# A change to a kernel

A Trainium2 kernel in raw Bass. Each change is traced through the code before it is run; then its result is given, and at the end why.

## The inputs

From the reference program:

~~~python
D_MODEL = 1024
BATCH = 1
SEQ = 256
DEPTH = 2
N_A_LAYERS = DEPTH // 2
N_B_LAYERS = DEPTH - N_A_LAYERS
D_FF = ((8 * D_MODEL // 3) + 127) // 128 * 128
CONV_WIDTH = 31
HEAD_DIM = 128
N_HEADS = D_MODEL // HEAD_DIM
MOBA_BLOCK = 256
MOBA_TOPK = 3
Q_CHUNK = 32
RMS_EPS = 1e-6
LN_EPS = 1e-5
MACARON_WEIGHT = 0.5
NEG_INF = -1e30
GRID_W = 64
NORM_EPS = 1e-6
NA_HEADS = 8
NA_HEAD_DIM = 64
NA_WIDTH = NA_HEADS * NA_HEAD_DIM
NA_KH_MAX = 8
NA_KW = 16
SSD_D_INNER = D_MODEL
SSD_HEAD_DIM = 64
SSD_HEADS = SSD_D_INNER // SSD_HEAD_DIM
SSD_GROUPS = 4
SSD_STATE = 128
SSD_CONV = 4
SSD_CHUNK = 128
SSD_CONV_DIM = SSD_D_INNER + 2 * SSD_GROUPS * SSD_STATE
DT_MIN = 0.001
DT_MAX = 0.1
EVEN_SPLITS = [NA_WIDTH, 2 * NA_WIDTH, 3 * NA_WIDTH,
               3 * NA_WIDTH + SSD_D_INNER,
               3 * NA_WIDTH + SSD_D_INNER + SSD_CONV_DIM]
EVEN_IN_WIDTH = 3 * NA_WIDTH + SSD_D_INNER + SSD_CONV_DIM + 2 * SSD_HEADS
EVEN_MIX_WIDTH = NA_WIDTH + SSD_D_INNER
def setup_inputs(seed=0):
    out = dict(first_inputs(seed))
    for name, value in second_inputs(seed + 1).items():
        if name != "x":
            out[name + "_2"] = value
    return out
def setup_inputs(seed=0):
    import zlib
    import numpy as np
    out = dict(_drawn_inputs(seed))
    spreads = {}
    factors = {'ffn_norm_post': 3.133,
     'kv_norm': 3.862,
     'even_mix_norm_2': 4.556,
     'na_q_norm_2': 8.0,
     'na_k_norm_2': 8.0,
     'na_rel_bias_2': 8.0,
     'ssd_conv_b_2': 8.0,
     'ssd_D_2': 200.0,
     'ssd_out_norm_2': 6.736,
     'odd_mix_norm_2': 8.0,
     'gqa_q_norm_2': 8.0,
     'gqa_k_norm_2': 8.0,
     'ffn_norm_2': 5.234}
    for name, (base, spread) in spreads.items():
        noise = np.random.default_rng([zlib.crc32(name.encode()), seed]).standard_normal(out[name].shape)
        drawn = base * np.exp(spread * noise) if base else spread * noise
        out[name] = __import__('jax').numpy.asarray(drawn.astype(out[name].dtype))
    for name, factor in factors.items():
        out[name] = (out[name] * factor).astype(out[name].dtype)
    return out
~~~

## The kernel

This version passes the check below. Parts that the changes do not touch are left out, as marked.

~~~python
from contextlib import ExitStack
import numpy as np
import concourse.bass as bass
from concourse import mybir
F32 = mybir.dt.float32
F32R = mybir.dt.float32r
ACT = mybir.ActivationFunctionType
ALU = mybir.AluOpType
AX = mybir.AxisListType
D = 1024
FF = 2816
NJ = FF // 256
RAW = 7
HALVED = 4
RING = 5
# ... lines 16 to 83 left out
def pack_stream(i):
# ... lines 85 to 89 left out
    def rows(w, r0):
        out.append(w[r0:r0 + 256].reshape(2, 128, 1024).transpose(1, 0, 2).reshape(128, 2048))
# ... lines 92 to 149 left out
STAGES = ("a", "conv", "b", "c", "attn", "d", "even", "e", "odd", "f")
PIECES = {"a": 33, "conv": 12, "b": 33, "c": 33, "attn": 16, "d": 33, "even": 24, "e": 33, "odd": 10, "f": 33}
FIRST = {s: sum(PIECES[q] for q in STAGES[:n]) for n, s in enumerate(STAGES)}
N_PIECES = sum(PIECES.values())
ENTRY = {"a": "pre00", "conv": "mixpre0", "b": "pre01", "c": "pre10", "attn": "kv", "d": "pre11", "even": "evenmix",
         "e": "ffn0", "odd": "oddmix", "f": "ffn1"}
AFTER = {s: ENTRY[q] for s, q in zip(STAGES, STAGES[1:])}
POST = {"a": "post00", "conv": "mixpost0", "b": "post01", "c": "post10", "attn": "mixpost1", "d": "post11"}
HALF = ("a", "b", "c", "d")
# ... lines 159 to 165 stand in the diff
    return 0 < j < NJ - 2
def pair_bank(j, t):
# ... lines 168 to 176 left out
class Steps:
    def __init__(self, sem):
        self.sem, self.n, self.at = sem, 0, {}
    def __call__(self, *step, by=1):
        self.n += by
        assert self.at.setdefault(step, self.n) == self.n, step
# ... lines 183 to 188 left out
class Waits:
    def __init__(self, engine):
        self.engine, self.seen = engine, {}
    def wait_ge(self, steps, *step):
        if isinstance(self.engine, Silent):
            return
        n = steps.at[step]
        if self.seen.get(steps, 0) < n:
            self.engine.wait_ge(steps.sem, n)
            self.seen[steps] = n
# ... lines 199 to 203 left out
def build(nc, x_in, w_in, rows_in, small_in, cols_in, bias_in, taps_in, rpb_in, cst_in, out):
    ctx = ExitStack()
    with ctx:
        def sb(name, shape, dt=F32, stack=ctx):
            return stack.enter_context(nc.sbuf_tensor(name, shape, dt))
        every = []
        def steps(name):
            every.append(Steps(ctx.enter_context(nc.semaphore("s_" + name))))
            return every[-1]
        ps = ctx.enter_context(nc.psum_tensor("ps", [128, 4096], F32))
        def bank(b, n=1):
            return ps[:, 512 * b:512 * (b + n)]
        sb("gap0", [128, 224])
        with ExitStack() as same:
            raw = sb("raw", [128, RAW, 2048], F32, same)
        wl = sb("wl", [128, RAW, 2048], F32R)
        wh = sb("wh", [128, RING, 2048], F32R)
# ... lines 221 to 333 left out
        with ExitStack() as ph:
            od = Room()
            od.qg = sb("qg", [128, 2, D], F32, ph)
# ... lines 337 to 346 left out
            rooms["odd"] = attention_room("g", ph)
        with ExitStack() as ph:
            rooms["f"] = ffn_room("f", ph)
        hi, lo, lo_pool = steps("hi"), steps("lo"), steps("lo_pool")
# ... lines 351 to 355 left out
        squared, act_hi, silu, hT_hi = steps("squared"), steps("act_hi"), steps("silu"), steps("hT_hi")
        kept, exped, copied = steps("kept"), steps("exped"), steps("copied")
        act_lo, hT_lo, scaled, added, product = steps("act_lo"), steps("hT_lo"), steps("scaled"), steps("added"), steps("product")
        peaked, weighed, convolved, roped, made = steps("peaked"), steps("weighed"), steps("convolved"), steps("roped"), steps("made")
        mean, rstd, pooled = steps("mean"), steps("rstd"), steps("pooled")
        landed = [steps(f"landed{n}") for n in range(RAW)]
# ... lines 362 to 369 left out
        def split_of(p):
            return (lo_pool, p) if (p,) in lo_pool.at else (lo, p)
        def hi_part(p, k):
            return wh[:, p % RING, :].rearrange("p (k n) -> p k n", k=k)
        def lo_part(p, k):
            return wl[:, p % RAW, :].rearrange("p (k n) -> p k n", k=k)
# ... lines 376 to 382 left out
        def M_of(u, r):
            return ev.xc[:, 4 * (u % 2) + 2 * r:4 * (u % 2) + 2 * r + 2, :].rearrange("p c (u n) -> p (c u) n", u=2)
# ... lines 385 to 391 stand in the diff
            return 6 if i == 7 else 7
        def gqa_root(h):
            a = 2 * (h % 8)
            return stat(("r", "qg", h // 8), 16)[:, a:a + 2]
# ... lines 396 to 415 left out
        def spectrum_of(n):
            return n // 2, slice(512 * (n % 2), 512 * (n % 2) + 512)
# ... lines 418 to 420 left out
        class Ring:
            def __init__(self, split):
                self.split, self.next = split, 0
            def room(self, done):
                return self.next < min(done + RING, N_PIECES)
            def fill(self, most, done):
                while most and self.room(done):
                    self.need(self.next + 1)
                    most -= 1
# ... lines 430 to 433 left out
        def tensor_program(pe, on):
            emptied = {}
            def clear(*banks):
                for b in banks:
                    for s in emptied.pop(b, ()):
# ... lines 439 to 449 left out
            def project(name, p, t, b, emptied_by, act=(xTh, xTl), bias=None, mid=None, late=None):
                on.wait_ge(act_lo, name, t, 0)
                clear(b)
                emptied[b] = [emptied_by]
                if bias is not None:
                    mm(bank(b), ones2[:, :], bias, True, False)
                for half in range(2):
                    if p + half < HALVED or p + half in LO_HALVED:
                        on.wait_ge(lo, p + half, "half")
                    else:
                        on.wait_ge(*split_of(p + half))
                    H, L = hi_part(p + half, 4), lo_part(p + half, 4)
                    for k in range(4):
                        kk = 4 * half + k
                        if k == 2 and (p + half < HALVED or p + half in LO_HALVED):
                            on.wait_ge(lo, p + half)
# ... lines 466 to 471 left out
                    if t == 1:
                        m.then_inc(*multiplied(p + half))
                    elif half == 1:
                        m.then_inc(*projected(p))
                    if half == 0 and mid:
                        mid()
            def project_t(name, p, act, b0, emptied_by, mid=None):
                on.wait_ge(act_lo, name, 0, 1)
                on.wait_ge(act_lo, name, 1, 1)
                on.wait_ge(*split_of(p))
                on.wait_ge(*split_of(p + 1))
# ... lines 483 to 500 left out
            def down(stage, p, t, lhs, first, last, emptied_by, mid=None):
                on.wait_ge(*split_of(p))
# ... lines 503 to 531 left out
                def turn(j, ts):
                    b = turn_bank(j, ts[0])
                    clear(b)
                    for t in ts:
                        on.wait_ge(product, f, j, t)
                    for ft in range(2):
                        for t in ts:
                            m = pe.transpose(bank(b)[:, 256 * ft + 128 * t:256 * ft + 128 * t + 128],
                                             r.hb[:, j % 2, t, 128 * ft:128 * ft + 128], ident[:, :])
                    m.then_inc(*turned(f, j, ts[0]))
                    emptied[b] = [(hT_lo, f, j, ts[0])]
# ... lines 543 to 579 left out
            def conv():
# ... lines 581 to 646 left out
                for t in range(2):
                    for q in range(4):
# ... lines 649 to 655 left out
                        on.wait_ge(*split_of(p))
# ... lines 657 to 676 left out
                def scores(i):
                    s = 2 * i
                    clear(s, s + 1)
                    on.wait_ge(copied, "qT", i // 2, i % 2)
                    on.wait_ge(copied, "kT", i // 2, i % 2)
                    for t in range(2):
                        n = 128 * (t + 1)
                        for hh in range(2):
                            h = 2 * i + hh
                            m = mm(bank(s + hh)[:, 256 * t:256 * t + n], at.qT[:, h, 128 * t:128 * t + 128], at.kT[:, h, 0:n], True, True)
                    m.then_inc(*scored("moba", i))
                    emptied[s] = emptied[s + 1] = [(weighed, "moba", i, 1)]
                def turn(i):
                    on.wait_ge(made, "moba", i)
                    for kk in range(2):
                        b = moba_turn(i) + kk
                        clear(b)
                        for hh in range(2):
                            for t in range(kk, 2):
                                m = pe.transpose(bank(b)[:, 256 * hh + 128 * t:256 * hh + 128 * t + 128],
                                                 r.sc[:, i % 3, t, hh, 128 * kk:128 * kk + 128], ident[:, :])
                        m.then_inc(*turned("moba", i, kk))
                        emptied[b] = [(copied, "moba", i, kk)]
# ... lines 700 to 744 left out
            def even():
# ... lines 746 to 834 left out
                def scores(i):
                    clear(6, 7)
                    on.wait_ge(copied, "qk", 1, 1)
                    on.wait_ge(copied, "win")
                    for hh in range(2):
                        mm(bank(6 + hh), ev.trir[:, 0, :], spread(ev.winr[:, :], 1, 8), True, False)
                    for t in range(2):
                        for hh in range(2):
                            u = slice(64 * hh, 64 * hh + 64)
                            m = mm(bank(6 + hh)[:, 256 * t:256 * t + 256], ev.qTn[u, i, 128 * t:128 * t + 128], ev.kTn[u, i, :], False, t == 1)
                    m.then_inc(*scored("hood", i))
                    emptied[6] = emptied[7] = [(weighed, "hood", i, 1)]
                def turn(i, kk):
                    on.wait_ge(made, "hood", i)
                    b = hood_bank(i, kk)
                    clear(b)
                    for hh in range(2):
                        for t in range(2):
                            m = pe.transpose(bank(b)[:, 256 * hh + 128 * t:256 * hh + 128 * t + 128],
                                             hood_P(i)[:, t, hh, 128 * kk:128 * kk + 128], ident[:, :])
                    m.then_inc(*turned("hood", i, kk))
                    emptied[b] = [(copied, "hood", i, kk)]
                def values(i):
                    clear(5)
                    for kk in range(2):
                        on.wait_ge(copied, "hood", i, kk)
                        for hh in range(2):
                            h = 2 * i + hh
                            m = mm(bank(5)[64 * hh:64 * hh + 64, 0:256], ev.vn[:, kk, 64 * h:64 * h + 64], hood_PT(i)[:, kk, hh, :], kk == 0, kk == 1)
                    m.then_inc(*valued("hood", i))
                    emptied[5] = [(act_lo, "ohood", i)]
# ... lines 866 to 881 left out
                emptied[2] = [(copied, "dtT")]
# ... lines 883 to 888 left out
                emptied[3] = [(made, "dt")]
# ... lines 890 to 950 left out
            def odd():
                p0 = FIRST["odd"]
                r = rooms["odd"]
                def kv_part(t):
                    project("oddmix", p0, t, 2 * t, (copied, "vg", t))
                def q_part(t, late=None):
                    project("oddmix", p0 + 2, t, 1 + 2 * t, (roped, "qg", 0, t), late=late)
                def kv_turn(t):
                    on.wait_ge(roped, "kg", t)
                    clear(6 + t)
                    transposes(6 + t, [od.kd[:, t, k, :, :].rearrange("p a d -> p (a d)") for k in range(4)]).then_inc(*flipped("kg", t))
                    emptied[6 + t] = [(copied, "kTg", t)]
                def q_turn(j, t):
                    on.wait_ge(roped, "qg", j, t)
                    b = gqa_turn_bank(j, t)
                    clear(b)
                    transposes(b, [od.qg[:, t, 512 * j + 128 * k:512 * j + 128 * k + 128] for k in range(4)]).then_inc(*flipped("qg", j, t))
# ... lines 968 to 977 stand in the diff
                        m = mm3(bank(t), xTh[:, kk, t, :], xTl[:, kk, t, :], H[:, k, :], L[:, k, :], kk == 0, kk == 7)
                    if t and n % 2:
# ... lines 980 to 982 left out
                def scores(i):
                    on.wait_ge(copied, "kTg", 1)
                    on.wait_ge(copied, "qTg", i // 4, 1)
                    clear(4, 5)
                    for t in range(2):
                        for hh in range(2):
                            u = slice(64 * hh, 64 * hh + 64)
                            m = mm(bank(4 + hh)[:, 256 * t:256 * t + 256], od.qTg[u, i, 128 * t:128 * t + 128], od.kTg[u, i // 2, :], True, True)
                    m.then_inc(*scored("gqa", i))
                    emptied[4], emptied[5] = [(exped, "gqa", i, 0)], [(exped, "gqa", i, 1)]
                def turn(i, kk):
                    on.wait_ge(made, "gqa", i)
                    b = gqa_bank(i, kk)
                    clear(b)
                    for hh in range(2):
                        for t in range(2):
                            m = pe.transpose(bank(b)[:, 256 * hh + 128 * t:256 * hh + 128 * t + 128],
                                             r.sc[:, i % 3, t, hh, 128 * kk:128 * kk + 128], ident[:, :])
                    m.then_inc(*turned("gqa", i, kk))
                    emptied[b] = [(copied, "gqa", i, kk)]
                def values(i):
                    b = gqa_out(i)
                    clear(b)
                    for kk in range(2):
                        on.wait_ge(copied, "gqa", i, kk)
                        for hh in range(2):
                            m = mm(bank(b)[64 * hh:64 * hh + 64, 0:256], od.vg[:, kk, 64 * (i // 2):64 * (i // 2) + 64],
                                   r.PT[:, i % 2, kk, hh, :], kk == 0, kk == 1)
                    m.then_inc(*valued("gqa", i))
                    emptied[b] = [(act_lo, "ogqa", i)]
# ... lines 1013 to 1019 stand in the diff
                    for half in range(2):
                        u = slice(512 * half, 512 * half + 512)
                        m = mm3(bank(2 * t + half), xTh[:, i, t, :], xTl[:, i, t, :], H[:, k, u], L[:, k, u], i == 0, i == 7)
                    if t == 1 and k == 1:
                        m.then_inc(*multiplied(p))
                    elif i == 7:
                        m.then_inc(*tail("odd"))
                    if i == 7:
                        emptied[2 * t] = emptied[2 * t + 1] = [post_step("odd", t)]
# ... lines 1029 to 1056 left out
                turn(2, 0)
                out(0, 0)
                turn(2, 1)
# ... lines 1060 to 1068 stand in the diff
                out(4, 1)
                values(6)
                turn(7, 0)
# ... lines 1072 to 1078 left out
                turn_in(AFTER["odd"], 0)
                out(7, 1)
            on.wait_ge(pooled, "still")
            still = wh[:, RING - 1, :]
# ... lines 1083 to 1095 left out
            odd()
# ... lines 1097 to 1100 left out
        def tmp_free(stage, t):
            before = [q for q in STAGES[:STAGES.index(stage)] if q in POST]
            if t:
                return (squared, AFTER[stage], 0) if AFTER[stage] in LATE else (added, stage, 0)
            return (squared, ENTRY[stage], 1) if ENTRY[stage] in LATE else (added, before[-1], 1)
        def summed(stage, t):
            return (multiplied, FIRST[stage] + PIECES[stage] - 1) if t else (tail, stage)
        def filled(p, t):
            return (multiplied, p + 1) if t else (projected, p)
        def input_free(stage):
            return {"conv": (multiplied, FIRST["conv"] + 11), "attn": (multiplied, FIRST["attn"] + 15),
                    "even": (multiplied, FIRST["even"] + 23), "odd": (multiplied, FIRST["odd"] + 9)}.get(
                stage, (multiplied, ffn_cols(stage, NJ - 1) + 1) if stage in rooms else None)
        def scalar_program(act, on):
            begun = []
            def split_half(p, n):
                u, step = slice(1024 * n, 1024 * n + 1024), (p,) if n else (p, "half")
                on.wait_ge((landed if n else half_landed)[p], p)
                act.activation(wh[:, p, u], raw[:, p, u], ACT.Copy).then_inc(*hi(*step))
                begun.append((p, n))
            def split(p):
                if p < HALVED:
                    for n in range(2):
                        if (p, n) not in begun:
                            split_half(p, n)
                    return
                on.wait_ge(landed[p % RAW], p)
                if p >= RING:
                    on.wait_ge(*used(p - RING))
                act.activation(wh[:, p % RING, :], raw[:, p % RAW, :], ACT.Copy).then_inc(*hi(p))
            ring = Ring(split)
            def norm_stat(name, stage, t):
# ... lines 1133 to 1138 left out
                if name in LATE and t:
                    on.wait_ge(squared, name, 0)
                act.activation(tmp[:, :] if name in LATE else xn[:, t, :], x[:, t, :], ACT.Square, accum_out=stat(("pre", name, t))).then_inc(*squared(name, t))
            def post_stat(stage, t):
# ... lines 1143 to 1145 left out
                act.activation(tmp[:, :], bank(2 * t, 2), ACT.Square, accum_out=stat(("post", stage, t))).then_inc(*squared("post", stage, t))
# ... lines 1147 to 1178 left out
            def ffn(f, free, beside=None):
                r, name, p0 = rooms[f], ENTRY[f], FIRST[f]
                def gate(j, t):
                    on.wait_ge(*filled(ffn_cols(f, j), t))
# ... lines 1183 to 1188 left out
                def turn(j, ts):
                    b = turn_bank(j, ts[0])
                    on.wait_ge(turned, f, j, ts[0])
                    if j >= 2:
                        on.wait_ge(multiplied, ffn_rows(f, j - 2))
                    u = slice(ts[0], ts[-1] + 1)
                    src = bank(b).rearrange("p (f t n) -> p f t n", f=2, t=2)[:, :, u, :]
                    act.activation(r.hTh[:, j % 2, :, u, :], src, ACT.Copy).then_inc(*hT_hi(f, j, ts[0]))
# ... lines 1197 to 1239 left out
            def conv():
                p0 = FIRST["conv"]
                def glu(j, t):
                    on.wait_ge(*filled(p0 + 2 * j, t))
# ... lines 1244 to 1330 left out
            def attn():
                p0 = FIRST["attn"]
                r = rooms["attn"]
                def v_part(j, t):
                    on.wait_ge(*filled(p0 + 2 * j, t))
                    act.activation(at.vv[:, t, 512 * j:512 * j + 512], bank(pair_bank(j, t)), ACT.Copy).then_inc(*copied("vv", j, t))
                def heads(what, p, dst, j, b0, n, scale):
# ... lines 1338 to 1342 left out
                def scores(i):
                    for t in range(2):
                        a = 12 * (i % 3) + 6 * t
                        P = r.sc[:, i % 3, t, :, 0:128 * (t + 1)]
                        on.wait_ge(peaked, "moba", i, t)
                        for hh in range(2):
                            e = act.activation(P[:, hh, :], P[:, hh, :], ACT.Exp, bias=r.sm[:, a + hh:a + hh + 1], accum_out=r.sm[:, a + 2 + hh:a + 3 + hh])
                        e.then_inc(*exped("moba", i, t))
                def turn(i):
                    for kk in range(2):
                        on.wait_ge(turned, "moba", i, kk)
                        if i >= 2:
                            on.wait_ge(valued, "moba", i - 2)
                        act.activation(r.PT[:, i % 2, kk, :, 128 * kk:256], halves(moba_turn(i) + kk, 2)[:, :, 128 * kk:256], ACT.Copy).then_inc(*copied("moba", i, kk))
                def values(i):
                    on.wait_ge(valued, "moba", i)
                    on.wait_ge(*used(p0 + 6))
                    act.activation(xTh[:, 2 * i:2 * i + 2, :, :], bank(moba_out(i)).rearrange("p (h t n) -> p h t n", h=2, t=2), ACT.Copy).then_inc(*act_hi("omoba", i))
# ... lines 1361 to 1409 left out
            def head_stat(dst, src, n, *name):
                act.activation(dst, src.rearrange("p (h d) -> p h d", d=64), ACT.Square).then_inc(*squared(*name))
            def even():
# ... lines 1413 to 1416 left out
                def z_part(j, t):
                    on.wait_ge(*filled(p0 + 2 * j, t))
# ... lines 1419 to 1469 left out
                def qk_stat(j, t):
                    on.wait_ge(*filled(p0 + 12 + 2 * j, t))
# ... lines 1472 to 1492 left out
                def v_part(t):
                    on.wait_ge(*filled(p0 + 16, t))
                    act.activation(ev.vn[:, t, :], bank(6 + t), ACT.Copy).then_inc(*copied("vn", t))
                def group_squares(l):
# ... lines 1497 to 1500 left out
                    a.then_inc(*squared("ssd", l))
# ... lines 1502 to 1506 left out
                def scores(i):
                    P, a = hood_P(i), 12 * (i % 3)
                    for t in range(2):
                        on.wait_ge(peaked, "hood", i, t)
                        for hh in range(2):
                            n = a + 6 * t + hh
                            e = act.activation(P[:, t, hh, :], P[:, t, hh, :], ACT.Exp, bias=ev.sm[:, n:n + 1], accum_out=ev.sm[:, n + 2:n + 3])
                        e.then_inc(*exped("hood", i, t))
                def turn(i, kk):
                    on.wait_ge(turned, "hood", i, kk)
                    if i >= 2:
                        on.wait_ge(valued, "hood", i - 2)
                    else:
                        on.wait_ge(weighed, "ssd", 7)
                        on.wait_ge(formed, "off", 1)
                    act.activation(hood_PT(i)[:, kk, :, :], halves(hood_bank(i, kk), 2), ACT.Copy).then_inc(*copied("hood", i, kk))
                def values(i):
                    on.wait_ge(valued, "hood", i)
                    on.wait_ge(squared, "ssd", 1)
                    act.activation(ev.oTh[:, i, :, :], bank(5)[:, 0:256].rearrange("p (t n) -> p t n", t=2), ACT.Copy).then_inc(*act_hi("ohood", i))
# ... lines 1527 to 1639 left out
            def odd():
                p0 = FIRST["odd"]
                r = rooms["odd"]
                def kv_stat(t):
                    on.wait_ge(*filled(p0, t))
# ... lines 1645 to 1650 left out
                    act.activation(od.kTg[:, :, 128 * t:128 * t + 128], halves(6 + t), ACT.Copy).then_inc(*copied("kTg", t))
                def q_stat(j, t):
                    n = 2 * j + t
# ... lines 1654 to 1665 stand in the diff
                            on.wait_ge(turned, "gqa", i - 3, 1)
                        for t in range(2):
                            e = act.activation(r.sc[:, i % 3, t, hh, :], bank(4 + hh)[:, 256 * t:256 * t + 256], ACT.Exp,
                                               bias=r.sm[:, a + t:a + t + 1], scale=rr[:, t:t + 1], accum_out=r.sm[:, a + 2 + t:a + 3 + t])
                        e.then_inc(*exped("gqa", i, hh))
                def turn(i, kk):
                    on.wait_ge(turned, "gqa", i, kk)
                    if i >= 2:
                        on.wait_ge(valued, "gqa", i - 2)
                    act.activation(r.PT[:, i % 2, kk, :, :], halves(gqa_bank(i, kk), 2), ACT.Copy).then_inc(*copied("gqa", i, kk))
                def values(i):
                    on.wait_ge(valued, "gqa", i)
                    on.wait_ge(multiplied, p0 + 5)
                    act.activation(xTh[:, i, :, :], bank(gqa_out(i))[:, 0:256].rearrange("p (t n) -> p t n", t=2), ACT.Copy).then_inc(*act_hi("ogqa", i))
# ... lines 1680 to 1685 left out
                q_stat(0, 0)
# ... lines 1687 to 1689 left out
                q_stat(0, 1)
                v_copy(1)
                ring.need(p0 + 6)
                k_copy(0)
                k_copy(1)
                q_turn(0, 0)
# ... lines 1696 to 1709 stand in the diff
                q_turn(1, 1)
                values(1)
                turn(2, 0)
                scores(3)
# ... lines 1714 to 1722 stand in the diff
                turn(7, 0)
                turn(7, 1)
                values(7)
                seam("odd", 0, p0 + 8)
                turn_in(AFTER["odd"], 0, free=(tail, "odd"))
                ring.fill(1, p0 + 9)
                seam("odd", 1, p0 + 10)
# ... lines 1730 to 1739 left out
            ffn("b", (multiplied, FIRST["conv"] + 11))
            ffn("c", input_free("b"))
            attn()
            ffn("d", (multiplied, FIRST["attn"] + 15))
            even()
            ffn("e", (multiplied, FIRST["even"] + 23))
            odd()
            ffn("f", (multiplied, FIRST["odd"] + 9))
        def vector_program(dve, on):
            TT, TS, STT = dve.tensor_tensor, dve.tensor_scalar, dve.scalar_tensor_tensor
            begun = []
            def split_half(p, n):
                u, step = slice(1024 * n, 1024 * n + 1024), (p,) if n else (p, "half")
# ... lines 1753 to 1758 stand in the diff
                        if (p, n) not in begun:
                            split_half(p, n)
                    return
# ... lines 1762 to 1769 stand in the diff
            def pre_scale(name, stage, t, of=None):
                if name not in LATE:
# ... lines 1772 to 1798 left out
            def turn_in(name, t, dst=(xTh, xTl)):
                for b in range(2):
                    on.wait_ge(act_hi, name, t, b)
                    u = slice(4 * b, 4 * b + 4)
                    TT(dst[1][:, u, t, :], halves(6 + b), dst[0][:, u, t, :].bitcast(F32), ALU.subtract).then_inc(*act_lo(name, t, b))
# ... lines 1804 to 1812 left out
            def tables(j):
                if j == 2:
                    on.wait_ge(copied, "dft")
                    TT(cv.dfl[:, :], cv.df[:, :], cv.dfh[:, :].bitcast(F32), ALU.subtract).then_inc(*made("dft"))
                    on.wait_ge(copied, "taps")
                    TT(cv.tl[:, :], cv.taps[:, :], cv.th[:, :].bitcast(F32), ALU.subtract).then_inc(*made("taps"))
                i = j - 2
                if i < 8:
                    row, both = bias_row_of(i), cv.bhl[0:2, 512 * i:512 * i + 512]
                    on.wait_ge(copied, "bias", i)
                    TT(row, row, both.bitcast(F32), ALU.subtract).then_inc(*made("bias_lo", i))
# ... lines 1824 to 1827 left out
            def ffn(f, beside=None):
                r, name, p0 = rooms[f], ENTRY[f], FIRST[f]
# ... lines 1830 to 1832 left out
                def turn(j, ts):
                    u = slice(ts[0], ts[-1] + 1)
                    src = bank(turn_bank(j, ts[0])).rearrange("p (f t n) -> p f t n", f=2, t=2)[:, :, u, :]
                    on.wait_ge(hT_hi, f, j, ts[0])
                    TT(r.hTl[:, j % 2, :, u, :], src, r.hTh[:, j % 2, :, u, :].bitcast(F32), ALU.subtract).then_inc(*hT_lo(f, j, ts[0]))
# ... lines 1838 to 1841 left out
                def gather(j):
                    on.wait_ge(hT_hi, f, j, 0)
                    TT(by_quarters(r.hTl, j), came(r, j), by_quarters(r.hTh, j).bitcast(F32), ALU.subtract).then_inc(*hT_lo(f, j, 0))
# ... lines 1845 to 1858 left out
                for j in range(2, NJ - 1):
                    p = ffn_cols(f, j)
# ... lines 1861 to 1891 left out
            def conv():
# ... lines 1893 to 1897 left out
                def u_lo(j, t):
                    on.wait_ge(act_hi, "u", j, t)
                    TT(cv.ul[:, j % 2, t, :], cv.u[:, j % 2, t, :], cv.uh[:, j % 2, t, :].bitcast(F32), ALU.subtract).then_inc(*act_lo("u", j, t))
# ... lines 1901 to 1916 left out
                def y_lo(j, w):
                    on.wait_ge(act_hi, "y", j, w)
                    TT(cv.yl[:, w, :, :], cv.y[:, w, :, :], cv.yh[:, w, :, :].bitcast(F32), ALU.subtract).then_inc(*act_lo("y", j, w))
# ... lines 1920 to 1927 left out
                def normal(t):
                    on.wait_ge(made, "mv", t)
                    on.wait_ge(rstd, "ln", t)
                    for b in range(2):
                        u = cv.ya[:, t, 512 * b:512 * b + 512]
                        TS(u, u, stat(("mv", t), 2)[:, 0:1], stat(("r", "ln", t)), ALU.subtract, ALU.mult).then_inc(*kept("ya", t, b))
                def begin(t, b):
# ... lines 1935 to 1937 left out
                    TT(xTl[:, v, t, :], u, xTh[:, v, t, :].bitcast(F32), ALU.subtract).then_inc(*act_lo("convout", t, b))
# ... lines 1939 to 2003 left out
            def attn():
# ... lines 2005 to 2030 left out
                def values(i):
                    on.wait_ge(act_hi, "omoba", i)
                    d = slice(2 * i, 2 * i + 2)
                    TT(xTl[:, d, :, :], bank(moba_out(i)).rearrange("p (h t n) -> p h t n", h=2, t=2), xTh[:, d, :, :].bitcast(F32), ALU.subtract).then_inc(*act_lo("omoba", i))
# ... lines 2035 to 2071 left out
            def head_sum(dst, n, *name):
                on.wait_ge(squared, *name)
# ... lines 2074 to 2077 left out
            def even():
# ... lines 2079 to 2084 left out
                def heads(ap):
# ... lines 2086 to 2103 left out
                def steps_middle():
# ... lines 2105 to 2107 left out
                    STT(d[5], d[3], -1.0, d[2], ALU.add, ALU.subtract).then_inc(*made("off"))
# ... lines 2109 to 2111 left out
                def steps_end():
                    on.wait_ge(made, "off_by")
                    on.wait_ge(copied, "ln")
                    TT(d[4], d[4], d[5], ALU.subtract).then_inc(*made("log"))
                    on.wait_ge(made, "log")
                    STT(d[0], d[0], 0.0, d[4], ALU.max, ALU.add).then_inc(*made("step"))
                    on.wait_ge(made, "step")
# ... lines 2119 to 2162 left out
                def entering(l):
                    on.wait_ge(copied, "xs", 1 - l, 1)
                    on.wait_ge(made, "dte")
                    TT(xe_of(l).rearrange("p (h d) -> p h d", d=64), heads(xn[:, 1 - l, :]), spread(ev.dte[:, l, :], 2, 64), ALU.mult).then_inc(*made("xe", l))
# ... lines 2167 to 2173 left out
                def crossed(l):
# ... lines 2175 to 2177 left out
                    TT(heads(tmp[:, :]), heads(bank(0, 2)), spread(ev.dec[:, 1 - l, :], 2, 64), ALU.mult).then_inc(*product("off", l))
                def skipped(l):
                    Dk = small[:, SMALL["dskip"][0]:SMALL["dskip"][0] + 16]
                    on.wait_ge(copied, "xs", l, 1)
                    if l:
                        on.wait_ge(made, "ssd_sum", 0)
                    TT(heads(ev.sk[:, :]), heads(xn[:, l, :]), spread(Dk, 2, 64), ALU.mult).then_inc(*made("xk", l))
                    on.wait_ge(made, "xk", l)
                    on.wait_ge(product, "off", l)
                    TT(ev.sk[:, :], ev.sk[:, :], tmp[:, :], ALU.add).then_inc(*made("ssd_skip", l))
# ... lines 2188 to 2205 left out
                def turn_ssd(l):
                    for b in range(2):
                        on.wait_ge(act_hi, "ssd", l, b)
                        u = slice(4 * b, 4 * b + 4)
                        TT(xTl[:, u, l, :], halves((2 if l else 6) + b), xTh[:, u, l, :].bitcast(F32), ALU.subtract).then_inc(*act_lo("ssd", l, b))
# ... lines 2211 to 2238 left out
                def values(i):
                    on.wait_ge(act_hi, "ohood", i)
                    TT(ev.oTl[:, i, :, :], bank(5)[:, 0:256].rearrange("p (t n) -> p t n", t=2), ev.oTh[:, i, :, :].bitcast(F32), ALU.subtract).then_inc(*act_lo("ohood", i))
# ... lines 2242 to 2244 left out
                TT(ev.wdl[:, :, :], wd, ev.wdh[:, :, :].bitcast(F32), ALU.subtract).then_inc(*made("wd"))
# ... lines 2246 to 2296 left out
                skipped(0)
                gated(0)
                weigh(4)
                ring.fill(1, p0 + 16)
# ... lines 2301 to 2313 stand in the diff
                normed(1)
                divide(1)
                scores(2)
                turn_ssd(1)
# ... lines 2318 to 2326 stand in the diff
                values(2)
                values(3)
                ring.fill(1, p0 + 21)
# ... lines 2330 to 2334 left out
            def odd():
                p0 = FIRST["odd"]
                r = rooms["odd"]
# ... lines 2338 to 2349 left out
                def rope(m, src, n, t, dst, *name):
# ... lines 2351 to 2353 left out
                    if before:
                        on.wait_ge(roped, *before[-1])
                    before.append(name)
# ... lines 2357 to 2361 left out
                    v.then_inc(*roped(*name))
# ... lines 2363 to 2365 left out
                def k_rope(t):
                    dst = od.kg[:, t, :].rearrange("p (h d) -> p h d", d=64)
                    head_scale(dst, bank(2 * t)[:, 0:256], 4, "kg", t)
                    on.wait_ge(made, "kg", t)
# ... lines 2370 to 2376 stand in the diff
                    head_sum(od.sq[:, :].rearrange("p (h d) -> p h d", d=64), 8, "qg", j, t)
                def scores(i):
                    on.wait_ge(scored, "gqa", i)
                    for hh in range(2):
                        a = 12 * (i % 3) + 6 * hh
                        dve.tensor_reduce(r.sm[:, a:a + 2], bank(4 + hh).rearrange("p (t n) -> p t n", t=2), AX.X, ALU.max, negate=True).then_inc(*made("peak", i, hh))
                        on.wait_ge(rstd, "qg", i // 4, 1)
                        on.wait_ge(made, "peak", i, hh)
                        TT(r.sm[:, a:a + 2], r.sm[:, a:a + 2], gqa_root(2 * i + hh), ALU.mult).then_inc(*peaked("gqa", i, hh))
# ... lines 2386 to 2395 left out
                def values(i):
                    on.wait_ge(act_hi, "ogqa", i)
                    TT(xTl[:, i, :, :], bank(gqa_out(i))[:, 0:256].rearrange("p (t n) -> p t n", t=2), xTh[:, i, :, :].bitcast(F32), ALU.subtract).then_inc(*act_lo("ogqa", i))
# ... lines 2399 to 2404 left out
                q_rope(0, 0)
                k_part(1)
                q_sum(0, 0)
                ring.fill(1, p0)
                k_rope(1)
                q_rope(0, 1)
# ... lines 2411 to 2424 stand in the diff
                scores(3)
                ring.fill(1, p0 + 3)
                values(1)
# ... lines 2428 to 2436 left out
                seam("odd", 0, p0 + 8)
                turn_in(AFTER["odd"], 0)
                ring.fill(1, p0 + 9)
                seam("odd", 1, p0 + 10)
# ... lines 2441 to 2456 left out
            odd()
            ffn("f")
        def gpsimd_program(pool, on):
# ... lines 2460 to 2465 left out
            def pre_root(name, t):
                on.wait_ge(squared, name, t)
                root((name, t), stat(("pre", name, t)), 1.0 / D, 1e-6)
            def post_root(stage, t):
                m = 4.0 if stage in HALF else 1.0
                on.wait_ge(squared, "post", stage, t)
# ... lines 2472 to 2483 left out
            def even():
# ... lines 2485 to 2491 left out
                def group_root(l):
                    on.wait_ge(squared, "ssd", l)
# ... lines 2494 to 2501 left out
            def odd():
                def head_root(name, n):
                    on.wait_ge(peaked, *name)
                    mul, add = (1.0 / 64, 1e-6) if name[0] == "kg" else (1.0, 64e-6)
                    to = None if name[0] == "kg" else stat(("r", "qg", name[1]), 16).rearrange("p (h t) -> p t h", t=2)[:, name[2], :]
# ... lines 2507 to 2509 left out
                head_root(("qg", 0, 0), 8)
                head_root(("qg", 0, 1), 8)
                head_root(("qg", 1, 0), 8)
                head_root(("qg", 1, 1), 8)
                seam("odd")
            pool.memset(mhalf[:, :], -0.5).then_inc(*pooled("mhalf"))
            pool.memset(wh[:, RING - 1, 0:640].bitcast(F32), 0.0).then_inc(*pooled("still"))
# ... lines 2517 to 2529 left out
        def sync_program(sp, on):
# ... lines 2531 to 2541 left out
            def fetch(upto):
                for p in range(loaded[0], upto):
                    if p in moves:
                        move(*moves.pop(p))
                    if p >= RAW:
                        on.wait_ge(*used(p - RAW))
                    if p < HALVED:
                        sp.dma_start(raw[:, p, 0:1024], w_in[p, :, 0:1024]).then_inc(*half_landed[p](p, by=16))
                        sp.dma_start(raw[:, p, 1024:2048], w_in[p, :, 1024:2048]).then_inc(*landed[p](p, by=16))
                    else:
                        sp.dma_start(raw[:, p % RAW, :], w_in[p]).then_inc(*landed[p % RAW](p, by=16))
# ... lines 2553 to 2561 left out
            def constant(dst, name, n, step):
                a = CST[name][0]
                sp.dma_start(dst, cst_in[:, a:a + n]).then_inc(*const_in[step](by=16))
# ... lines 2565 to 2588 left out
            on.wait_ge(squared, "pre00", 1)
# ... lines 2590 to 2643 left out
        for program, engine in programs:
# ... lines 2645 to 2666 left out
~~~

## The check

Each version is built for the chip and then run in the instruction-level simulator with its race detector on. The run must end, and the outputs must be finite and agree with the reference within bounds. A version can fail by a data race, a semaphore race, a deadlock, NaN or inf, wrong values, a read of memory that it has not written, or a refusal by the build. The simulator fills memory that was never written with NaN and refuses most reads of bytes that still belong to an earlier tile.

## Change 1, to the kernel above

~~~diff
--- before.py
+++ after.py
@@ -159,7 +159,7 @@
 LATE = {ENTRY[s] for s in "abcdef"}
 def ffn_cols(f, j):
     return FIRST[f] + (3 * j - 1 if j else 0)
-LO_HALVED = [ffn_cols(f, 1) + 1 for f in "cd"]
+LO_HALVED = [ffn_cols(f, 1) + 1 for f in "cd"] + [FIRST["odd"] + 5, FIRST["odd"] + 6]
 def ffn_rows(f, j):
     return FIRST[f] + (3 * j + 4 if j < NJ - 1 else 32)
 def carried(j):
@@ -385,7 +385,7 @@
         def xe_of(l):
             return ev.xc[:, 12 - 4 * l:16 - 4 * l, :].rearrange("p c n -> p (c n)")
         def gqa_turn_bank(j, t):
-            return 2 + t if j else 6 + t
+            return 2 + t if j else 4 + t
         def gqa_bank(i, kk):
             return 4 + kk if i == 7 else 6
         def gqa_out(i):
@@ -968,10 +968,10 @@
                     emptied[b] = [(copied, "qTg", j, t)]
                 def q_quarter(t, n):
                     p = p0 + 4 + n // 2
-                    on.wait_ge(*split_of(p))
+                    on.wait_ge(lo, p, *(("half",) if n == 2 else ()))
                     if n == 0:
                         clear(t)
-                        emptied[t] = [(roped, "qg", 1, t)]
+                        emptied[t] = [(squared, "qg", 1, t)]
                     H, L = hi_part(p, 4), lo_part(p, 4)
                     for k in range(2 * (n % 2), 2 * (n % 2) + 2):
                         kk = 4 * (n // 2) + k
@@ -1013,7 +1013,7 @@
                 def out(i, t):
                     p, k = p0 + 6 + i // 2, i % 2
                     on.wait_ge(act_lo, "ogqa", i)
-                    on.wait_ge(*split_of(p))
+                    on.wait_ge(lo, p, *(("half",) if i == 0 else ()))
                     if i == 0:
                         clear(2 * t, 2 * t + 1)
                     H, L = hi_part(p, 2), lo_part(p, 2)
@@ -1060,9 +1060,9 @@
                 out(0, 1)
                 for i in range(3, 7):
                     scores(i + 1)
+                    values(i - 1)
                     if i > 3:
                         out(i - 3, 1)
-                    values(i - 1)
                     turn(i, 0)
                     out(i - 2, 0)
                     turn(i, 1)
@@ -1654,12 +1654,14 @@
                     on.wait_ge(*filled(p0 + 2 + 2 * j, t))
                     if n:
                         on.wait_ge(peaked, "qg", (n - 1) // 2, (n - 1) % 2)
+                    if j:
+                        on.wait_ge(roped, "qg", 1, t)
                     head_stat(od.sq[:, :].rearrange("p (h d) -> p h d", d=64), bank((1, 3, 0, 1)[n]), 8, "qg", j, t)
                 def q_turn(j, t):
                     on.wait_ge(flipped, "qg", j, t)
                     act.activation(od.qTg[:, 4 * j:4 * j + 4, 128 * t:128 * t + 128], halves(gqa_turn_bank(j, t)), ACT.Copy).then_inc(*copied("qTg", j, t))
-                def scores(i):
-                    for hh in range(2):
+                def scores(i, heads=(0, 1)):
+                    for hh in heads:
                         a, rr = 12 * (i % 3) + 6 * hh, gqa_root(2 * i + hh)
                         on.wait_ge(peaked, "gqa", i, hh)
                         if i >= 3:
@@ -1696,14 +1698,14 @@
                 q_turn(0, 1)
                 ring.fill(1, p0 + 2)
                 scores(0)
+                ring.fill(1, p0 + 3)
                 q_stat(1, 0)
-                ring.fill(1, p0 + 3)
+                turn(0, 0)
                 scores(1)
-                turn(0, 0)
-                q_stat(1, 1)
                 turn(0, 1)
                 turn(1, 0)
                 scores(2)
+                q_stat(1, 1)
                 q_turn(1, 0)
                 values(0)
                 turn(1, 1)
@@ -1714,9 +1716,15 @@
                 for i in range(3, 7):
                     turn(i - 1, 1)
                     ring.fill(1, p0 + i + 1)
-                    scores(i + 1)
-                    values(i - 1)
-                    turn(i, 0)
+                    if i == 3:
+                        scores(i + 1, (0,))
+                        turn(i, 0)
+                        scores(i + 1, (1,))
+                        values(i - 1)
+                    else:
+                        scores(i + 1)
+                        values(i - 1)
+                        turn(i, 0)
                 turn(6, 1)
                 ring.fill(1, p0 + 8)
                 values(6)
@@ -1753,6 +1761,11 @@
                 on.wait_ge(hi, *step)
                 TT(wl[:, p, u], raw[:, p, u], wh[:, p, u].bitcast(F32), ALU.subtract).then_inc(*lo(*step))
                 begun.append((p, n))
+            def lo_half(p, n):
+                u, step = slice(1024 * n, 1024 * n + 1024), (p,) if n else (p, "half")
+                on.wait_ge(hi, p)
+                TT(wl[:, p % RAW, u], raw[:, p % RAW, u], wh[:, p % RING, u].bitcast(F32), ALU.subtract).then_inc(*lo(*step))
+                begun.append((p, n))
             def split(p):
                 if p < HALVED:
                     for n in range(2):
@@ -1762,8 +1775,8 @@
                 on.wait_ge(hi, p)
                 if p in LO_HALVED:
                     for n in range(2):
-                        u, step = slice(1024 * n, 1024 * n + 1024), (p,) if n else (p, "half")
-                        TT(wl[:, p % RAW, u], raw[:, p % RAW, u], wh[:, p % RING, u].bitcast(F32), ALU.subtract).then_inc(*lo(*step))
+                        if (p, n) not in begun:
+                            lo_half(p, n)
                     return
                 TT(wl[:, p % RAW, :], raw[:, p % RAW, :], wh[:, p % RING, :].bitcast(F32), ALU.subtract).then_inc(*lo(p))
             ring = Ring(split)
@@ -2301,13 +2314,13 @@
                 weigh(5)
                 crossed(1)
                 normed(0)
+                skipped(1)
                 weigh(6)
                 turn_ssd(0)
                 weigh(7)
                 ring.fill(1, p0 + 17)
                 ring.need(p0 + 22)
                 scores(0)
-                skipped(1)
                 gated(1)
                 divide(0)
                 scores(1)
@@ -2318,9 +2331,9 @@
                 divide(2)
                 ring.fill(1, p0 + 18)
                 values(0)
-                ring.fill(1, p0 + 19)
                 scores(3)
                 values(1)
+                ring.fill(1, p0 + 19)
                 divide(3)
                 ring.fill(1, p0 + 20)
                 ring.need(p0 + 24)
@@ -2370,7 +2383,10 @@
                     rope(1, dst, 4, t, [od.kd[:, t, :, 0, :], od.kd[:, t, :, 1, :]], "kg", t)
                 def q_rope(j, t):
                     b = (1, 3, 0, 1)[2 * j + t]
-                    on.wait_ge(squared, "qg", j, t)
+                    if j:
+                        on.wait_ge(*filled(p0 + 4, t))
+                    else:
+                        on.wait_ge(squared, "qg", j, t)
                     rope(0, bank(b).rearrange("p (h d) -> p h d", d=64), 8, t,
                          [od.qg[:, t, 512 * j:512 * j + 512].rearrange("p (h d) -> p h d", d=64)], "qg", j, t)
                 def q_sum(j, t):
@@ -2411,14 +2427,15 @@
                 ring.need(p0 + 6)
                 q_sum(0, 1)
                 scores(0)
-                ring.fill(1, p0 + 2)
+                q_rope(1, 0)
                 scale(0)
                 scores(1)
-                q_rope(1, 0)
                 q_sum(1, 0)
+                lo_half(p0 + 6, 0)
                 scale(1)
                 scores(2)
                 q_rope(1, 1)
+                ring.fill(1, p0 + 2)
                 scale(2)
                 values(0)
                 q_sum(1, 1)
~~~

### Trace

1. The hunks, in order.
- `LO_HALVED` gains p0+5 and p0+6 (p0 = FIRST["odd"] = 33+12+33+33+16+33+24+33 = 217, so 222 and 223): their low parts post `lo(p,"half")`, then `lo(p)`.
- `gqa_turn_bank(0,t)`: banks 6,7 become 4,5.
- PE `q_quarter`: waits on `lo`, on the "half" step at n == 2; `emptied[t]` becomes `(squared,"qg",1,t)`; banks 0,1.
- PE `out`: waits on `lo`, on "half" at i == 0.
- PE loop: `values(i-1)` moves before `out(i-3,1)`; banks 7 and 2,3.
- ACT `q_stat`: waits `roped("qg",1,t)` for j = 1; `scores` gains `heads`.
- ACT order: `turn(0,0)` before `scores(1)`; `q_stat(1,1)` after `scores(2)`.
- ACT loop: trip i = 3 splits `scores(4)` round `turn(3,0)`.
- DVE: new `lo_half`; `split` skips halves in `begun`.
- DVE even: `skipped(1)` earlier; one `ring.fill` later.
- DVE `q_rope`: for j = 1 waits `filled(p0+4,t)`.
- DVE odd: `q_rope(1,0)` earlier, `lo_half(p0+6,0)` new, `ring.fill(1,p0+2)` later.

2. Do the half waits cover what TensorE reads? In `q_quarter`, n = 2 gives p = p0+5 and k in `range(0,2)` of `lo_part(p,4)`: columns 0 to 1023, the n = 0 half. n = 3 reads k = 2,3 and waits for the full `lo(p)`. In `out`, i = 0 gives p = p0+6, k = 0 of `lo_part(p,2)`, columns 0 to 1023; i = 1 waits for the full step. The whole of `wh` is written before `hi(p)`, which `lo_half` waits on. Both waits cover their bytes.

3. The pieces on DVE. `ring.need(p0+6)` splits through p0+5, both halves. `lo_half(223,0)` writes `wl` slot 223 % 7 = 6 and reads `wh` slot 223 % 5 = 3. Its `hi(223)` comes from ACT's `ring.fill(1,p0+2)`: next 223 < 219+5, so it splits, after `used(218)`. DVE's later `ring.fill(1,p0+2)` finds (223,0) in `begun` and writes only n = 1. `lo` still counts half, then full. `wl` slot 6 last held piece 216, and `hi(223)` follows `landed`, which follows `used(216)` in `fetch`. Direct waits on `lo` assume that pieces 221 to 226 never go to `lo_pool`; parts of the GpSimd program are left out.

4. Banks 4,5 for `q_turn(0,t)`. It calls `clear(b)` and sets `emptied[b] = [(copied,"qTg",j,t)]`. PE `scores(0)` waits `copied("qTg",0,1)`, which on ACT follows copy (0,0), and then runs `clear(4,5)`. ACT reads through the same `gqa_turn_bank`. The earlier users of 4,5 are in lines left out.

5. Do ACT and DVE meet on banks 0,1? The Trainium skill, "PSUM — Partial Sum Buffer", warns that two engines on one bank collide even when both read. The chain is now PE fill, then DVE `rope` (`filled(p0+4,t)`: `projected(p0+4)` or `multiplied(p0+5)`), then ACT Square (`on.wait_ge(roped, "qg", 1, t)`), then PE `clear` on `squared("qg",1,t)`. ACT is the last reader, and `emptied[t]` names it. `out(0,0)` clears 0 and 1, so it waits for both squares.

6. Does `out(0,0)` now close a cycle? It needs `squared("qg",1,1)`, which ACT posts after `scores(2)`. That needs `peaked("gqa",2)`, from DVE `scores(2)`, from PE `scores(2)`. ACT `q_stat(1,1)` needs `roped("qg",1,1)`, just after DVE `scores(2)`, and `peaked("qg",1,0)` from the earlier `q_sum(1,0)`. `out(0,0)` follows PE `turn(2,0)`, which needs `made("gqa",2)` from `scale(2)`, later on DVE than `q_rope(1,1)`. All of these precede it.

7. Do the moved waits near trips 0 to 2 block? DVE `q_rope(1,0)` now stands before `scale(0)` and needs `projected(p0+4)`, so all four t = 0 quarters. ACT `q_stat(1,0)` waited on the same `filled` before `turn(0,0)`, but PE `turn(0,0)` needs `made("gqa",0)`. If a t = 0 quarter followed PE `turn(0,0)`, DVE and PE would wait on each other. ACT `turn(0,0)` before `scores(1)` needs `scale(0)`, and DVE `scores(1)` needs PE `scores(1)`, whose `clear(4,5)` needs only `exped(0,·)`. The PE order (lines 1029 to 1056) is left out.

8. The loop, trip i = 3. PE: `scores(4)`, `values(2)`, `turn(3,0)`, `out(1,0)`, `turn(3,1)`. ACT: `turn(2,1)`, `scores(4,(0,))`, `turn(3,0)`, `scores(4,(1,))`, `values(2)`. ACT `turn(3,0)` needs `turned(3,0)`; PE gets there with `copied(2,1)` and `made(3)`, neither of which needs ACT `values(2)`. `out(1,0)` needs `act_lo("ogqa",1)`, from trip 2. PE `scores(5)` needs `exped(4,1)`, and PE `values(3)` clears bank 7 on `act_lo("ogqa",2)`, which ACT reaches without trip 4. `PT[:, 1]` is guarded by `valued("gqa",1)`. At i = 6, `values(5)` precedes `out(3,1)`, on separate banks with their own waits. No cycle forms.

9. `skipped(1)` moved up. Its lines wait `copied("xs",1,1)` and `made("ssd_sum",0)`, write `ev.sk`, wait `product("off",1)` from `crossed(1)` two calls earlier, and then read `tmp`. Does `ev.sk` still have a reader from l = 0? `gated(0)` has run and the `ssd_sum` wait guards it. Whether `normed(0)`, `turn_ssd(0)` or ACT `group_squares(0)` read `ev.sk`, and whether `sk` shares bytes with buffers of `weigh(6)` and `weigh(7)`, lies in lines left out. The printed `turn_ssd` reads banks and `xTh` only.

10. The even fill. `ring.need(p0+22)` has already split through p0+21. `fill(1,p0+18)` takes p0+22, and `fill(1,p0+19)` takes p0+23 after `values(1)`. Any PE step that needs p0+23 would have to precede `scored("hood",3)` or `valued("hood",1)` to block; the last piece of the stage is printed nowhere in those functions.

11. `od.sq` and `od.qg`. `q_stat(1,1)` overwrites `od.sq` after `peaked("qg",1,0)`, and `q_sum(1,1)` waits `squared` in `head_sum`. `rstd("qg",1,1)` is first needed by DVE `scores(4)`, and its source `q_sum(1,1)` precedes `scores(3)`. ACT reaches `q_stat(1,1)` with nothing from after `values(0)` on DVE, but DVE `values(0)` comes before `q_sum(1,1)` and needs ACT `values(0)`, after `q_turn(1,0)`, which needs only `roped("qg",1,0)` and banks 2,3 cleared. `rope` guards its scratch with `on.wait_ge(roped, *before[-1])`.

12. Weighing. No printed line shows a fault that is certain. The riskiest new access is DVE `q_rope(1,t)` reading banks 0,1 ahead of ACT's Square; `on.wait_ge(roped, "qg", 1, t)` in `q_stat` closes it, and the new `emptied[t]` closes the PE overwrite. What remains open rests on left-out lines: first a deadlock through the PE order of step 7, then a race on `ev.sk` or banks 4,5. The forecast is that this version passes.

Verdict before the run: it passes the check (chance of passing: 66 in 100).

### Result

The version passed the check.

## Why change 1 passed

A near version failed with a data race:

~~~text
PsumBankConflict: PSUM bank conflict (core 0): Activation READ(ps) and the earlier DVE READ(ps) both use PSUM bank 0, partitions 0-31, and nothing orders them: the earlier instruction is DVE instruction #907 and engine Activation is only synchronized with DVE instructions through #905.
Prior Instruction I-11933 : DVE TensorTensor out=[dt.float32@r1_set:[[512, 128], [1, 512]]] in=[dt.float32@ps_set:[[4096, 128], [1, 512]], dt.float32@gcs_set:[[512, 128], [0, 8], [1, 64]]] op=AluOpType.mult  update:S[s_made]++1
[cut]
~~~

From that version to this one:

~~~diff
--- before.py
+++ after.py
@@ -972,5 +972,5 @@
                     if n == 0:
                         clear(t)
-                        emptied[t] = [(roped, "qg", 1, t), (squared, "qg", 1, t)]
+                        emptied[t] = [(squared, "qg", 1, t)]
                     H, L = hi_part(p, 4), lo_part(p, 4)
                     for k in range(2 * (n % 2), 2 * (n % 2) + 2):
@@ -1655,4 +1655,6 @@
                     if n:
                         on.wait_ge(peaked, "qg", (n - 1) // 2, (n - 1) % 2)
+                    if j:
+                        on.wait_ge(roped, "qg", 1, t)
                     head_stat(od.sq[:, :].rearrange("p (h d) -> p h d", d=64), bank((1, 3, 0, 1)[n]), 8, "qg", j, t)
                 def q_turn(j, t):
@@ -1697,12 +1699,12 @@
                 ring.fill(1, p0 + 2)
                 scores(0)
+                ring.fill(1, p0 + 3)
                 q_stat(1, 0)
-                ring.fill(1, p0 + 3)
                 turn(0, 0)
                 scores(1)
                 turn(0, 1)
-                q_stat(1, 1)
                 turn(1, 0)
                 scores(2)
+                q_stat(1, 1)
                 q_turn(1, 0)
                 values(0)
~~~

The weak place is PSUM banks 0 and 1 in the odd stage. The change replaced `on.wait_ge(squared, "qg", j, t)` in DVE `q_rope` by `on.wait_ge(*filled(p0 + 4, t))` for j = 1. ACT `q_stat` waits on the same `filled` step, so both engines become free to read `bank((1, 3, 0, 1)[n])` together: bank 0 for t = 0, bank 1 for t = 1. The old wait ordered ACT before DVE.

The rule is from the Trainium skill, "PSUM — Partial Sum Buffer": two engines on one bank and quadrant collide, reads included, and can get wrong data. The new `on.wait_ge(roped, "qg", 1, t)` in `q_stat` puts the Square after the rope. ACT is then the last reader, so `emptied[t] = [(squared, "qg", 1, t)]` alone guards TensorE's overwrite.

The near version lacked that wait. Its `emptied[t]` named both readers, which holds TensorE back but does not order the readers. The message shows an Activation read and an earlier DVE read of bank 0, with ACT synchronized through DVE #905 and the read at #907. I-11933 multiplies `ps_set` by `gcs_set` into `r1_set`, likely inside `rope` of `q_rope(1, 0)`; the ACT side is likely `q_stat(1, 0)`. This version on a chip: not run.

The trace in hindsight. Step 5 decided it: it set out the chain fill, `rope`, Square, `clear` on banks 0 and 1 and quoted the wait whose absence broke the near version. Step 11 is false in one detail: PE `q_turn(1, 0)` clears only bank 2, from `gqa_turn_bank(1, 0)`, not banks 2,3; its conclusion stands. Step 8 found no cycle without seeing the VectorE order of the loop, which is left out. Steps 3, 4, 7 and 9 named left-out lines; step 10 also rested on the unprinted PE order of `even`, and step 5 took `roped` to follow every bank read in the partly printed `rope`. The pass settles, for the simulated run, the doubts over `lo_pool` (3), earlier users of banks 4,5 (4), the cycle through PE `turn(0,0)` (7), `ev.sk` (9) and the later fill (10).

To carry over. When a change removes or reverses the wait between a ScalarE reader and a VectorE reader of one PSUM bank, check that a wait between the two readers still exists; waits on the producer, or the producer's wait on both, do not order them. Then check that the step that frees the bank is the last reader's.
